# A change to a kernel

A Trainium2 kernel in raw Bass. Each change is traced through the code before it is run; then its result is given, and at the end why.

## The inputs

From the reference program:

~~~python
D_MODEL = 1024
BATCH = 1
SEQ = 256
DEPTH = 1
CTX_LEN = 256
GRID_W = 64
EPS = 1e-6
N_MOD = 6
GDN_HEADS = 8
GDN_HEAD_DIM = 128
GDN_WIDTH = GDN_HEADS * GDN_HEAD_DIM
GDN_CHUNK = 64
CONV_SIZE = 3
GLA_HEADS = 4
GLA_KEY_DIM = D_MODEL // 2
GLA_VALUE_DIM = D_MODEL
GLA_DK = GLA_KEY_DIM // GLA_HEADS
GLA_DV = GLA_VALUE_DIM // GLA_HEADS
GLA_GATE_RANK = 16
GLA_GATE_NORMALIZER = 16.0
GLA_CHUNK = 64
N_EXPERTS = 32
TOP_K = 4
D_EXPERT = D_MODEL
SWIGLU_LIMIT = 7.0
SWIGLU_ALPHA = 1.702
MOE_BLOCK = 128
IN_SPLITS = (GDN_WIDTH, GDN_WIDTH, GDN_WIDTH, GDN_WIDTH, 2 * GDN_HEADS, 2 * GDN_HEADS,
             GLA_KEY_DIM, GLA_KEY_DIM, GLA_VALUE_DIM, GLA_VALUE_DIM, 2 * GLA_GATE_RANK, 2 * D_MODEL)
D_IN = 4 * GDN_WIDTH + 4 * GDN_HEADS + 2 * GLA_KEY_DIM + 2 * GLA_VALUE_DIM + 2 * GLA_GATE_RANK + 2 * D_MODEL
F32 = jnp.float32
_first_inputs = first_inputs
_narrow_inputs = first_inputs
DEPTH_2 = 2
N_META = 16
A_HEAD_DIM = 64
A_W = D_MODEL // 2
IDX_HEADS = 8
def setup_inputs(seed=0):
    out = dict(first_inputs(seed))
    for name, value in second_inputs(seed + 1).items():
        if name != "x":
            out[name + "_2"] = value
    return out
def setup_inputs(seed=0):
    import zlib
    import numpy as np
    out = dict(_drawn_inputs(seed))
    spreads = {}
    factors = {'diff_lambda_2': 4.054}
    for name, (base, spread) in spreads.items():
        noise = np.random.default_rng([zlib.crc32(name.encode()), seed]).standard_normal(out[name].shape)
        drawn = base * np.exp(spread * noise) if base else spread * noise
        out[name] = jnp.asarray(drawn.astype(out[name].dtype))
    for name, factor in factors.items():
        out[name] = (out[name] * factor).astype(out[name].dtype)
    return out
~~~

## The kernel

This version passes the check below. Parts that the changes do not touch are left out, as marked.

~~~python
import contextlib
import math
import concourse.bass as bass
import numpy as np
from concourse import mybir
from concourse.alu_op_type import AluOpType as ALU
F32 = mybir.dt.float32
FR = mybir.dt.float32r
U32 = mybir.dt.uint32
ACT = mybir.ActivationFunctionType
AX = mybir.AxisListType
P = 128
D = 1024
KT = D // P
CTX, LAT = 256, 256
TOK = CTX + LAT
EPS = 1e-6
C = 64
NT = TOK // P
GDN_H, GLA_H = 8, 4
# ... lines 21 to 27 left out
COL_GQ, COL_GK, COL_GV, COL_RB, COL_LR, COL_GATE = 4128, 4640, 5152, 6176, 7200, 7232
# ... lines 29 to 32 left out
META = 16
# ... lines 34 to 37 left out
SLOTS = 64
# ... lines 39 to 45 left out
K_FOLD = K_SLOT + P
Q = P // 4
K_QUAD = K_FOLD + SLOTS
K_N = K_QUAD + Q
HP = P // 2
# ... lines 51 to 84 left out
        for lv in range(LEVELS - 1):
# ... lines 86 to 93 left out
    cs = np.stack([np.tile(np.cos(ang), (4, 1)), np.tile(np.sin(ang), (4, 1))], 1).astype(np.float32)
# ... lines 95 to 115 left out
    def wait(self, n=None):
# ... lines 117 to 123 left out
def stage(nc, names, held=()):
    with contextlib.ExitStack() as ctx:
        sems = [ctx.enter_context(nc.semaphore(n)) for n in names.split()]
        with nc.Block(no_gpsimd_drain=True) as block:
            yield (block, *sems)
        with nc.Block(no_gpsimd_drain=True) as block:
            every = [*sems, *held]
            @block.vector
            def _(dve):
                for s in every[0::4]:
                    dve.sem_clear(s)
            @block.scalar
            def _(act):
                for s in every[1::4]:
                    act.sem_clear(s)
            @block.tensor
            def _(pe):
                for s in every[2::4]:
                    pe.sem_clear(s)
            @block.sync
            def _(sp):
                for s in every[3::4]:
                    sp.sem_clear(s)
# ... lines 147 to 149 left out
        def _(dve):
            for s in sems[0::4]:
                dve.sem_clear(s)
        @block.scalar
        def _(act):
            for s in sems[1::4]:
                act.sem_clear(s)
        @block.tensor
        def _(pe):
            for s in sems[2::4]:
                pe.sem_clear(s)
        @block.sync
        def _(sp):
            for s in sems[3::4]:
                sp.sem_clear(s)
def rsqrt_stage(nc, tag, ps, src, tiles, n, width, ones, sq, rinv, mean_of, eps=EPS):
    with stage(nc, f"{tag}_sq {tag}_sum {tag}_var {tag}_std {tag}_inv") as (block, squared, summed, var, std, inv):
        @block.vector
        def _(dve):
            for k in range(tiles):
                dve.tensor_tensor(sq[:, k, :n], src(k), src(k), ALU.mult).then_inc(squared, 1)
            dve.wait_ge(summed, 1)
            dve.tensor_scalar(rinv, ps[:, :n], 1.0 / mean_of, eps, ALU.mult, ALU.add).then_inc(var, 1)
            dve.wait_ge(std, 1)
            dve.reciprocal(rinv, rinv).then_inc(inv, 1)
        @block.tensor
        def _(pe):
            for k in range(tiles):
                pe.wait_ge(squared, k + 1)
                ins = pe.matmul(ps[:, :n], ones, sq[:, k, :n], start=(k == 0), stop=(k == tiles - 1))
            ins.then_inc(summed, 1)
        @block.scalar
        def _(act):
            act.wait_ge(var, 1)
            act.activation(rinv, rinv, ACT.Sqrt).then_inc(std, 1)
def both_types(ctx, nc, name, shape):
    with nc.sbuf_tensor(name, shape, F32) as plain:
        pass
    return plain, ctx.enter_context(nc.sbuf_tensor(f"{name}_r", shape, FR))
class Split:
    def __init__(self, raw, lo, hi, xs):
        self.raw, self.lo, self.hi, self.xs = raw, lo, hi, xs
    @classmethod
    def alloc(cls, ctx, nc, name, n):
        raw, lo = both_types(ctx, nc, f"{name}_raw", [P, KT, 8 * P])
        hi = ctx.enter_context(nc.sbuf_tensor(f"{name}_hi", [P, RING_HI, 8 * P], FR))
        xs = ctx.enter_context(nc.sbuf_tensor(f"{name}_xs", [P, RING_HI, 2, n], FR))
        return cls(raw, lo, [hi[:, i, :] for i in range(RING_HI)], xs)
def split_project(nc, tag, ps, buf, wview, blocks, tiles, rhs, n, evac):
    cols = tiles * P
    raw, lo, hi, xs = buf.raw, buf.lo, buf.hi, buf.xs
# ... lines 201 to 203 left out
        def _(sp):
            with sp.Fori(0, blocks) as b:
                for k in range(KT):
                    sp.wait_ge(used, b * KT + (k + 1))
                    sp.dma_start(raw[:, k, :cols], wview(b, k)).then_inc(loaded[k], 16)
        @block.scalar
        def _(act):
            with act.Fori(0, blocks) as b:
                for k in range(KT):
                    act.wait_ge(loaded[k], b * 16 + 16)
                    act.wait_ge(used, b * KT + (k + 1 + KT - RING_HI))
                    act.activation(xs[:, k % RING_HI, 0, :n], rhs(b, k), ACT.Copy).then_inc(his, 1)
                    act.activation(hi[k % RING_HI][:, :cols], raw[:, k, :cols], ACT.Copy).then_inc(his, 1)
        @block.tensor
        def _(pe):
            pe.sem_inc(used, KT)
            with pe.Fori(0, blocks) as b:
                for k in range(KT):
                    pe.wait_ge(los, b * 2 * KT + 2 * (k + 1))
                    x_hi, x_lo = xs[:, k % RING_HI, 0, :n], xs[:, k % RING_HI, 1, :n]
                    for m in range(tiles):
                        w_hi = hi[k % RING_HI][:, m * P:(m + 1) * P]
                        w_lo = lo[:, k, m * P:(m + 1) * P]
                        if k == 0:
                            pe.wait_ge(taken, b * tiles + (m + 1))
                        pe.matmul(ps[m][:, :n], w_hi, x_hi, start=(k == 0), stop=False)
                        pe.matmul(ps[m][:, :n], w_hi, x_lo, start=False, stop=False)
                        ins = pe.matmul(ps[m][:, :n], w_lo, x_hi, start=False, stop=(k == KT - 1))
                        if k == KT - 1:
                            ins.then_inc(done, 1)
                    if k < KT - 1:
                        ins.then_inc(used, 1)
                pe.wait_ge(done, b * tiles + tiles)
                pe.sem_inc(used, 1)
# ... lines 238 to 262 left out
RING_HI = 4
# ... lines 264 to 266 left out
def build(nc, a, out):
    with contextlib.ExitStack() as ctx:
        def sb(name, shape, c=ctx, dt=F32):
            return c.enter_context(nc.sbuf_tensor(name, shape, dt))
        ps = Banks(ctx.enter_context(nc.psum_tensor("banks", [P, 8, 512], F32)))
        con = sb("con", [P, K_N])
        vec = sb("vec", [P, 8 * P])
        xT = sb("xT", [P, KT, LAT])
        modT = sb("modT", [P, 48, 2])
        metaT = sb("metaT", [P, KT, META])
# ... lines 277 to 297 stand in the diff
class First:
    def __init__(self, ctx, nc, hT_lo):
        def sb(name, shape, dt=F32):
            return ctx.enter_context(nc.sbuf_tensor(name, shape, dt))
        self.gcon = sb("gcon", [P, G_N])
        self.rowc = sb("rowc", [P, 2, 2 * GDN_H])
        with nc.sbuf_tensor("hot2", [32, 2 * T2], F32) as self.hot, nc.sbuf_tensor("rel2", [32, 12], F32) as self.rel:
            pass
        self.XT = sb("XT", [P, 2, 3 * P])
        with nc.sbuf_tensor("meta_tok", [META, D], F32) as self.meta:
            pass
        self.X = sb("X", [P, 2, NT, P])
# ... lines 310 to 315 stand in the diff
        self.hot_in = ctx.enter_context(nc.semaphore("ba_hot"))
        self.loaded = [ctx.enter_context(nc.semaphore(f"gdn_w{n}")) for n in range(4)]
    def load(self, sp, a, h, n):
# ... lines 319 to 325 stand in the diff
        stg = sb("stg", [P, 8, P])
        tokens = first.tokens
        allT = sb("allT", [P, KT, TOK])
# ... lines 329 to 334 stand in the diff
            (0, V_C, a["c"].rearrange("a (k p) -> (a k) p", p=P)),
# ... lines 336 to 354 left out
        mod_in = [ctx.enter_context(nc.semaphore(f"mod_in{k}")) for k in range(KT)]
        def quarter(g):
            return slice(g * Q, (g + 1) * Q)
        bmod = vec[:, V_BMOD:V_BMOD + 48]
        with stage(nc, "pre_rows pre_late pre_tok pre_con pre_t pre_late_t pre_k pre_e pre_late_e pre_tok_e mod_cs mod_latent mod_mm mod_row "
# ... lines 360 to 363 left out
            def _(sp):
                sp.dma_start(con[:, :], a["k_con"]).then_inc(con_in, 16)
                sp.dma_start(tokens[:, 0:2, :], a["ctx"].rearrange("a (t p) d -> p (a t) d", p=P)).then_inc(tok_in, 16)
                sp.dma_start(tokens[:, 2:4, :], a["x"].rearrange("a (t p) d -> p (a t) d", p=P)).then_inc(tok_in, 16)
                for k in range(KT):
                    sp.dma_start(ring[:, k, :], a["w_mod"][0][k * P:(k + 1) * P, 0:4 * 512]).then_inc(mod_in[k], 16)
                sp.dma_start(wba[:, :, :], a["w_in"][0, :, COL_BETA:COL_BETA + 32].rearrange("(k p) n -> p k n", p=P)).then_inc(wba_in, 16)
                for n in range(4):
                    first.load(sp, a, 0, n)
                for d, (al, dt) in enumerate((("a_log_f", "dt_bias_f"), ("a_log_b", "dt_bias_b"))):
                    for n, x in enumerate((al, dt)):
                        sp.dma_start(first.rowc[:, n, d * GDN_H:(d + 1) * GDN_H], a[x].broadcast_to([P, GDN_H])).then_inc(first.w_ready, 16)
                sp.dma_start(first.gcon[:, :], a["k_gdn"]).then_inc(first.w_ready, 16)
                sp.dma_start(first.hot[:, :], a["k_hot"]).then_inc(first.hot_in, 16)
                sp.dma_start(first.rel[:, :], a["rel_bias_2"]).then_inc(first.hot_in, 16)
                sp.dma_start(first.meta[:, :], a["meta_2"]).then_inc(first.hot_in, 16)
            @block.gpsimd
            def _(pool):
                pool.memset(pairs[:, :, :], 0.0).then_inc(latent, 1)
                pool.wait_ge(tok_v, KT)
                pool.tensor_copy(xT[:, :, :], allT[:, :, CTX:TOK]).then_inc(latent, 1)
            @block.scalar
            def _(act):
                for g, r, src in rows:
                    act.dma_start(stg[r:r + src.shape[0], g, :], src).then_inc(rows_in if g < 2 else late_in, 16)
                    if g == 1 and r == 16:
                        for half in range(2):
                            act.dma_start(stg[20:22, 1, half * 64:half * 64 + 64], a["diff_norm_2"]).then_inc(rows_in, 16)
                act.wait_ge(rows_v, 2)
                act.activation(cs[:, :, :], vec[:, V_C:V_C + 16].rearrange("p (s k) -> p k s", s=2), ACT.Silu)
                act.wait_ge(latent, 1)
                act.activation(pairs[:, :, 0:2], vec[:, V_C:V_C + 16].rearrange("p (s k) -> p k s", s=2), ACT.Silu).then_inc(cs_in, 1)
                act.preload_act_table(ACT.Sqrt)
                for k in range(KT):
                    act.wait_ge(tok_v, k + 1)
                    act.activation(sq[:, k, :], allT[:, k, :], ACT.Square).then_inc(squared, 1)
                act.wait_ge(var, 1)
                act.activation(rinv[:, :], rinv[:, :], ACT.Sqrt).then_inc(std, 1)
                act.wait_ge(gained, 2)
                act.wait_ge(scaled, KT)
                for k in range(KT):
                    act.activation(hT[:, k, CTX:TOK], allT[:, k, CTX:TOK], ACT.Identity, scale=gain[:, k, 0:1], bias=modT[:, k, 0:1])
# ... lines 406 to 443 left out
            def _(dve):
# ... lines 445 to 471 left out
                dve.tensor_scalar(gain[:, :, :], modT[:, KT:2 * KT, :], 1.0, None, ALU.add).then_inc(gained, 1)
                dve.wait_ge(gained, 1)
                dve.tensor_tensor(gain[:, :, :], gain[:, :, :],
                                  vec[:, V_MIX:V_MIX + KT].unsqueeze(2).broadcast_to([P, KT, 2]), ALU.mult).then_inc(gained, 1)
                dve.wait_ge(gained, 2)
# ... lines 477 to 483 stand in the diff
        def sb(name, shape):
            return ctx.enter_context(nc.sbuf_tensor(name, shape, F32))
        def sems(names):
            return [ctx.enter_context(nc.semaphore(f"gdn_{n}")) for n in names.split()]
        H2 = 2 * H
        brow = sb("brow2", [12, 2 * T2])
# ... lines 490 to 506 left out
        kT = sb("kT", [P, TOK])
        qT = sb("qT", [P, LAT])
        qg = sb("qg", [P, 2, LAT])
        att = sb("att", [P, 2, 2, P])
# ... lines 511 to 518 left out
        S = sb("S", [P, 2, 3, P])
# ... lines 520 to 523 left out
        gcon, hot, rel, meta, rowc, loaded, XT, X = first.gcon, first.hot, first.rel, first.meta, first.rowc, first.loaded, first.XT, first.X
        w_raw, w_lo, w_hi, hT_hi, hT_lo = first.w_raw, first.w_lo, first.w_hi, first.hT_hi, first.hT_lo
        w_ready, hot_in = first.w_ready, first.hot_in
# ... lines 527 to 530 left out
        def over(kind, d, h, ts=slice(0, NT)):
# ... lines 532 to 552 left out
        (k_mm, v_mm, q_mm, z_mm, k_tr, q_tr, v_tr, kT_mm, qT_mm, gram_mm, qk_mm, m_tr, x_mm, up_mm, w_mm, u_mm,
         ws_mm, su_mm, o_mm, f_tr) = sems(
            "k_mm v_mm q_mm z_mm k_tr q_tr v_tr kT_mm qT_mm gram_mm qk_mm m_tr x_mm up_mm w_mm u_mm ws_mm su_mm o_mm f_tr")
        (k_in, v_in, q_in, z_in, silu_k, silu_v, silu_q, silu_z, dec_ex, attd_ex, eg_ex, x_sb, w_sb, squared, std,
         v_sb, kT_sb, qT_sb, o_sb) = sems(
            "k_in v_in q_in z_in silu_k silu_v silu_q silu_z dec_ex attd_ex eg_ex x_sb w_sb squared std v_sb kT_sb qT_sb o_sb")
        (conv, m_v, tt_v, var_v, rin_v, k_v, q_v, on_v, vn_v, s_v, att_v, qg_v, y_v) = sems(
# ... lines 560 to 565 stand in the diff
        part = kT
        def quarter(g):
            return slice(g * Q, (g + 1) * Q)
        NL = LEVELS - 1
        K_AT = ((0, 1), (2, 3), (4,), (5,), (6,), (7,))
        def w_round(act, h, n):
            u = 4 * h + n
            act.wait_ge(loaded[n], 16 * (h + 1))
            if u >= W_HI:
                act.wait_ge((k_mm, v_mm, q_mm, z_mm)[(u - W_HI) % 4], (u - W_HI) // 4 + 1)
# ... lines 576 to 580 left out
        def project(pe, h, n, out, lo, ks):
            u = 4 * h + n
            for k in ks:
# ... lines 584 to 587 left out
                hi = w_hi[:, u % W_HI, k, :]
# ... lines 589 to 650 left out
        def qz_out(act, h):
            act.wait_ge(q_mm, h + 1)
            act.wait_ge(z_mm, h + 1)
            act.activation(padl[:, 2, 1:ROWS + 1, 1:GRID + 1], ps[6][:, 0:LAT].rearrange("p (r c) -> p r c", r=ROWS),
                           ACT.Copy).then_inc(q_in, 1)
            if h >= 3:
                act.wait_ge(y_v, h - 2)
            act.activation(za[:, h % 3, :], ps[6][:, LAT:TOK], ACT.Copy).then_inc(z_in, 1)
        (ba_sum, ba_sb, mm, on_act, on_dve, zeroed, rows, row_act, bias_mm, brow_v) = sems(
            "ba_sum ba_sb ba_mm ba_act ba_v ba_zero ba_row ba_ra ba_bias ba_brow")
        def row_of(pe, h, d, bank):
            for t in range(NT):
                ins = pe.matmul(bank[:, t * P:(t + 1) * P], la[:, t, d * H + h:d * H + h + 1].broadcast_to([P, P]),
                                gcon[:, G_INC + d * P:G_INC + (d + 1) * P], start=True, stop=True)
            ins.then_inc(rows, 1)
        def row_out(act, h, d, bank):
            act.wait_ge(rows, 2 * h + d + 1)
# ... lines 668 to 673 stand in the diff
            def gates_pe(pe):
                pe.wait_ge(wba_in, 16)
                for k in range(KT):
                    ins = pe.matmul(ps[3][quarter(k % 4), :], wba[:, k, :], hT[:, k, :], start=(k < 4), stop=(k >= 4))
                ins.then_inc(ba_sum, 1)
                pe.wait_ge(ba_sb, 1)
                for t in range(NT):
                    ins = pe.matmul(ps[0][:, t * Q:(t + 1) * Q], part[:, t * P:(t + 1) * P], con[:, K_QUAD:K_QUAD + Q], start=True, stop=True)
                ins.then_inc(mm, 1)
                project(pe, 0, 0, ps[6][:, :], 0, range(KT)).then_inc(k_mm, 1)
                pe.wait_ge(on_dve, 8)
                pe.wait_ge(w_ready, 80)
# ... lines 686 to 745 left out
            def gates_dve(dve):
# ... lines 747 to 794 left out
                for i in range(2):
                    dve.wait_ge(bias_mm, i + 1)
                    dve.tensor_copy(brow[:, i * T2:(i + 1) * T2], ps[i][0:12, 0:T2]).then_inc(brow_v, 1)
                dve.wait_ge(bias_mm, 3)
                dve.tensor_copy(metaT[:, :, :], ps[2][:, 0:KT * META].rearrange("p (k t) -> p k t", k=KT)).then_inc(brow_v, 1)
            @block.sync
            def _(sp):
                gates_sp(sp)
                for h in range(2, H):
                    for n, used in enumerate((k_mm, v_mm, q_mm, z_mm)):
                        sp.wait_ge(used, h)
                        first.load(sp, a, h, n)
                    i = 2 * (h - 2)
# ... lines 808 to 813 stand in the diff
                    for d in range(2):
# ... lines 815 to 828 left out
                for s in range(-1, H + 1):
                    if s == 0:
                        pe.wait_ge(brow_v, 3)
                    if live(s):
# ... lines 833 to 841 left out
                        for lv in range(1, LEVELS):
# ... lines 843 to 874 left out
                            for d in range(2):
                                pe.wait_ge(x_sb, 2 * NL * s + 2 * (lv - 1) + d + 1)
                                if last:
                                    for t in range(NT):
                                        at0 = (t // 2 + 1) * P + d * HP
# ... lines 880 to 882 left out
                                else:
                                    for t, g, b in TILES:
                                        at0 = t * (P + HP) + HP + g * HP
# ... lines 886 to 892 left out
                    if live(s):
                        for d in range(2):
# ... lines 895 to 901 left out
                            for t in range(NT):
# ... lines 903 to 908 stand in the diff
                            if n == 2 and live(s) and live(s + 2):
                                pe.wait_ge(row_act, 2 * (s + 2) + 2)
                            for t in range(lo, NT):
                                ins = pe.transpose(ps[b][:, (t - lo) * P:(t - lo + 1) * P], acc[:, n, t * P:(t + 1) * P], ident)
# ... lines 913 to 915 left out
                    for i in range(KT):
# ... lines 917 to 920 left out
                        if live(s):
                            if i in (0, 2, 4):
# ... lines 923 to 928 stand in the diff
                            ins = pe.transpose(ps[4][:, t * P:(t + 1) * P], ktok[:, t, :], ident)
                        ins.then_inc(kT_mm, 1)
                        pe.wait_ge(q_v, s + 2)
                        for t in range(2):
                            ins = pe.transpose(ps[7][:, t * P:(t + 1) * P], qtok[:, t, :], ident)
# ... lines 934 to 1057 left out
            def _(dve):
# ... lines 1059 to 1062 left out
                for s in range(-1, H + 1):
                    if live(s):
                        for lv in range(LEVELS):
# ... lines 1066 to 1078 left out
                            if lv == 0:
# ... lines 1080 to 1088 left out
                                for d in range(2):
                                    dve.tensor_tensor(qg[:, d, :], qT[:, :], eg[:, d, :], ALU.mult).then_inc(qg_v, 1)
                            if live(s + 1):
                                taps(dve, c, s + 1, shares[lv], shares[lv + 1])
                            if lv == NL and live(s + 2):
                                w_rest(dve, s + 2, 1)
# ... lines 1095 to 1101 stand in the diff
                    def new_rows(i):
                        if live(s):
# ... lines 1104 to 1123 left out
                    if live(s + 1) or live(s - 1):
# ... lines 1125 to 1128 left out
                            dve.tensor_scalar(nstd[:, 4:6], nsum[:, 4:6], float(P), P * EPS, ALU.mult, ALU.add)
                            ins = dve.tensor_scalar(nstd[:, 0:4], nsum[:, 0:4], EPS, None, ALU.add)
# ... lines 1131 to 1136 stand in the diff
                    if live(s + 2) and live(s):
                        w_rest(dve, s + 2, 2)
# ... lines 1139 to 1160 left out
                    if live(s - 1):
                        dve.wait_ge(f_tr, s)
# ... lines 1163 to 1168 stand in the diff
            def _(pool):
                gates_pool(pool)
                for s in range(-1, H - 1):
                    h = s + 1
                    pool.wait_ge(row_act, 2 * h + 2)
# ... lines 1174 to 1196 left out
                    if s < 0:
                        pool.wait_ge(on_act, 7)
                        pool.wait_ge(on_dve, 12)
# ... lines 1200 to 1207 left out
                        pool.tensor_tensor(kd[:, d, :, :], ktok[:, :, :], over(EREST, d, h), ALU.mult).then_inc(kd_p, 1)
        clear_all(nc, (k_mm, v_mm, q_mm, z_mm, k_tr, q_tr, v_tr, kT_mm, qT_mm, gram_mm, qk_mm, m_tr, x_mm, up_mm, w_mm, u_mm,
# ... lines 1210 to 1218 stand in the diff
    DV = 2 * P
# ... lines 1220 to 1243 stand in the diff
        otok = sb("lotok", [P, 2, DV])
# ... lines 1245 to 1251 stand in the diff
        def load_mod(sp, u):
            g, half = 4 + u // 2, u % 2
            sp.dma_start(mod_ring[:, u % 3], a["w_mod"][0][half * 4 * P:(half + 1) * 4 * P, g * 512:(g + 1) * 512]
# ... lines 1255 to 1300 stand in the diff
                def late(*units):
                    for u in units:
                        sp.wait_ge(mod_v, KT // 2 * (u - 2))
                        load_mod(sp, u)
                for u in range(3):
                    load_mod(sp, u)
                load_head(sp, 1)
                late(3, 4, 5)
                for h in range(GLA_H - 2):
                    sp.wait_ge(rb_mm, 2 * h + 2)
                    load_head(sp, h + 2)
                    late(*range(6 + 4 * h, 10 + 4 * h))
                late(14, 15)
# ... lines 1314 to 1325 stand in the diff
                        pe.wait_ge(z_v, 2 * h + 1)
                        for k in range(KT):
                            ins = pe.matmul(ps[6][:, 0:LAT], w[:, k, 0:P], hT[:, k, CTX:], start=(k == 0), stop=(k == KT - 1))
                        ins.then_inc(q_mm, 1)
                    elif part == 2:
                        pe.wait_ge(z_v, 2 * h + 2)
                        for k in range(KT):
                            ins = pe.matmul(ps[7][:, :], w[:, k, P:2 * P], hT[:, k, :], start=(k == 0), stop=(k == KT - 1))
# ... lines 1334 to 1430 left out
            def _(dve):
# ... lines 1432 to 1546 left out
                def norm(h, part):
# ... lines 1548 to 1553 left out
                    elif part == 1:
                        dve.wait_ge(sq_a, h + 1)
                        dve.tensor_scalar(oinv[:, :], osum[:, :], 1.0 / DV, EPS, ALU.mult, ALU.add).then_inc(var_v, 1)
                    elif part == 2:
                        dve.wait_ge(std_a, h + 1)
                        dve.reciprocal(oinv[:, :], oinv[:, :]).then_inc(inv_v, 1)
                        dve.wait_ge(inv_v, h + 1)
                        dve.tensor_tensor(otok[:, :, :], otok[:, :, :], oinv[:, :].unsqueeze(2).broadcast_to([P, 2, DV]),
                                          ALU.mult).then_inc(n_v, 1)
                    else:
                        dve.wait_ge(turn_mm, h + 1)
                        dve.wait_ge(silu_a, 2 * h + 2)
                        for e in range(2):
# ... lines 1567 to 1572 stand in the diff
                    for i in range(8):
                        if i < 7:
# ... lines 1575 to 1581 left out
                        elif i == 1:
                            dve.wait_ge(mod_mm, 1)
                            for n in range(2):
                                dve.tensor_copy(mod_ring[:, 0, n, :], ps[6 + n][:, :]).then_inc(mod_sb, 1)
                        elif i == 4:
                            dve.wait_ge(mod_mm, 2)
# ... lines 1588 to 1593 left out
            def _(act):
# ... lines 1595 to 1601 left out
                for h in range(GLA_H):
# ... lines 1603 to 1614 left out
                    for e in range(2):
                        act.wait_ge(rb_mm, 2 * h + e + 1)
                        if h >= 2:
                            act.wait_ge(y_v, h - 1)
                        act.activation(rb[:, h % 2, e, :], ps[6 + e][:, 0:LAT], ACT.Silu).then_inc(silu_a, 1)
                for h in range(GLA_H - 2, GLA_H):
                    root(h)
class Units:
    def __init__(self, ctx, nc, a):
        self.order = stream_order()
        self.w_gu, self.w_down = a["w_gu"][0], a["w_down"][0]
        self.raw = [ctx.enter_context(nc.sbuf_tensor(f"moe_raw{u}", [P, 16 * P], F32, side="right")) for u in range(EARLY_UNITS)]
        self.wr = ctx.enter_context(nc.sbuf_tensor("wr", [P, KT, E_N], F32, side="right"))
        self.br = ctx.enter_context(nc.sbuf_tensor("br", [P, E_N], F32, side="right"))
        self.wr_in = ctx.enter_context(nc.semaphore("r_w"))
        self.loaded = [ctx.enter_context(nc.semaphore(f"unit_in{u}")) for u in range(UNITS)]
    def load(self, sp, n):
        ph, e, q = self.order[n]
        w = self.w_down[e, q * 2 * P:(q + 1) * 2 * P, :] if ph == "d" else \
# ... lines 1634 to 1640 stand in the diff
    at_u = {key: n for n, key in enumerate(U)}
    done_b = {key: n for n, key in enumerate(BLOCKS)}
    phases = ("gate", "outa", "outb", "outm")
    xk = {(ph, k): p * KT + k for p, ph in enumerate(phases) for k in range(KT)}
    with contextlib.ExitStack() as ctx:
# ... lines 1646 to 1652 stand in the diff
        yb = sb("y_b", [P, KT, LAT])
        loads = " ".join(f"mg_in{u}" for u in range(RING))
        with stage(nc, "mg_his mg_los mg_used mg_xhi mg_xlo mg_done mg_taken mg_gated mg_yb " + loads) as \
                (block, his, los, used, x_hi, x_lo, done, taken, gated, yb_v, *loaded):
            def x_of(ph, k):
                return {"gate": hT[:, k, CTX:], "outa": yaT[:, k, :], "outb": ybT[:, k, :], "outm": y[:, k, :]}[ph]
# ... lines 1659 to 1663 left out
            def _(sp):
                for n, (ph, h, k) in enumerate(U):
                    if n >= RING:
                        sp.wait_ge(used, n - RING + 1)
                    w = {"gate": a["w_in"][0][:, COL_GATE:], "outa": a["w_out_a"][0], "outb": a["w_out_b"][0], "outm": a["w_out"][0]}[ph]
                    sp.dma_start(raw[n % RING][:, :], w[k * P:(k + 1) * P, h * W:(h + 1) * W]).then_inc(loaded[n % RING], 16)
                sp.dma_start(units.wr[:, :, :], a["w_router"][0].rearrange("(k p) n -> p k n", p=P)).then_inc(units.wr_in, 16)
                sp.dma_start(units.br[:, :], a["b_router"].broadcast_to([P, E_N])).then_inc(units.wr_in, 16)
                for n in range(EARLY_UNITS):
                    units.load(sp, n)
# ... lines 1674 to 1789 left out
        self.eng, self.sem, self.item, self.per, self.n = eng, sem, item, per, 0
# ... lines 1791 to 1796 left out
UNITS, OVER_UNITS, LATE_UNITS, EARLY_UNITS = 18, 12, 3, 6
# ... lines 1798 to 1808 left out
def experts(nc, a, ps, con, vec, xT, modT, ident, ones, units):
    RMAX = LAT // SLOTS
    NJ = RMAX * E_N
    order, raw, loaded = units.order, units.raw, units.loaded
    place = {unit: n for n, unit in enumerate(order)}
    w_gu, w_down = a["w_gu"][0], a["w_down"][0]
    with contextlib.ExitStack() as ctx:
        def sb(name, shape, dt=F32):
            return ctx.enter_context(nc.sbuf_tensor(name, shape, dt))
# ... lines 1818 to 1823 left out
        with contextlib.ExitStack() as early:
            def tmp(name, shape, dt=F32):
                return early.enter_context(nc.sbuf_tensor(name, shape, dt))
# ... lines 1827 to 1896 left out
        with stage(nc, names, held=[*loaded, wr_in]) as (block, hot, gath, x_out, used, gu_out, turned, t_free, glu, clip,
                                               sig, act_ready, slots, s_out, y_out, bd_in,
                                               r_squared, norm_sum, r_var, r_std, h_ready, logits, h_tok, exps, ranks, h_act,
                                               gate_t, on_dve, scat, o_hot, o_gath, o_x_out,
                                               o_used, o_gu_out, o_turned, o_t_free, o_glu, o_sig, o_act_ready,
                                               o_gcol, o_gt_mm, o_gt_out, o_y_out, o_sc_mm, o_added, o_act_v, o_squared, o_summed, o_var, o_settled, out_act,
# ... lines 1903 to 2244 left out
            def _(sp):
                sp.dma_start(bd, a["b_down"][0]).then_inc(bd_in, 16)
                for n in range(EARLY_UNITS, UNITS - LATE_UNITS):
                    units.load(sp, n)
                sp.wait_ge(on_dve, marks["end"])
                for n in range(UNITS - LATE_UNITS, UNITS):
                    units.load(sp, n)
                for n in range(UNITS, len(order)):
                    sp.wait_ge(used, n - UNITS + 1)
                    units.load(sp, n)
                some = flag_of(sp)
                sp.wait_ge(res, KT)
                further_sp(sp, some)
# ... lines 2258 to 2394 left out
QA, KA, VA, QI, QB, KB, VB, QC, KC, VC, GC = 0, 4, 8, 12, 16, 18, 20, 22, 24, 26, 28
# ... lines 2396 to 2415 left out
    first = l < DEPTH2 - 1
# ... lines 2417 to 2420 left out
    t, br, _, ms = group
# ... lines 2422 to 2461 left out
    exp_n, run = {}, 0
# ... lines 2463 to 2471 left out
    part = table([(l, i, h) for l in range(DEPTH2) for i, g in enumerate(GR[l]) for h in range(len(passes(g)))])
# ... lines 2473 to 2499 left out
        def sb(name, shape, dt=F32, c=ctx):
            return c.enter_context(nc.sbuf_tensor(name, shape, dt))
        hT = sb("h2", [P, KT, T2])
        big = sb("big2", [P, 4 * KT, T2])
        cat = sb("cat", [P, KT, T2])
        cs = sb("cs2", [P, 2, T2])
# ... lines 2506 to 2511 left out
        hi = [sb(f"w2_hi{u}", [P, UNIT2], FR) for u in range(HI2)]
# ... lines 2513 to 2516 left out
        at0 = sb("ret_at0", [META, 4, T2])
# ... lines 2518 to 2543 left out
        spare = [flat[:, VA * T2 + i * 512:VA * T2 + (i + 1) * 512] for i in range(4)] + \
            [flat[:, VB * T2:VB * T2 + 512], flat[:, VC * T2:VC * T2 + 512]]
        sq, fin = big[:, 0:KT, 0:LAT], big[:, KT:2 * KT, 0:LAT]
# ... lines 2547 to 3509 left out
~~~

## The check

Each version is built for the chip and then run in the instruction-level simulator with its race detector on. The run must end, and the outputs must be finite and agree with the reference within bounds. A version can fail by a data race, a semaphore race, a deadlock, NaN or inf, wrong values, a read of memory that it has not written, or a refusal by the build. The simulator fills memory that was never written with NaN and refuses most reads of bytes that still belong to an earlier tile. The race detector takes semaphore waits and drains, with what follows from them, as order. Queue order serves between TensorE's matmuls and transposes, except in the row-tile case below; on another engine it does not order a compute instruction's write after an earlier compute instruction's read, whatever the distance. It also counts as data races, when nothing orders them, two engines on one PSUM bank and 32-partition quadrant, reads included; two matmuls from different row tiles of one tiling mode into one bank and quadrant; and two Pool instructions in which different Q7 cores both read or both write the same 16 partitions, the cores being counted from each operand's start partition. A wait on an engine's compute instruction covers its earlier compute instructions. Most reads of SBUF or PSUM bytes last written under another tensor's name are refused, padding included.

## Change 1, to the kernel above

~~~diff
--- before.py
+++ after.py
@@ -277,21 +277,26 @@
         cs = sb("cs", [P, KT, 2])
         rows_stored = ctx.enter_context(nc.semaphore("bias_rows_stored"))
         wba_in = ctx.enter_context(nc.semaphore("wba_in"))
+        lr_in = ctx.enter_context(nc.semaphore("lr_in"))
+        head0_in = ctx.enter_context(nc.semaphore("gla_w0"))
         ident, ones = con[:, K_ID:K_ID + P], con[:, K_ONE:K_ONE + P]
         ring = ctx.enter_context(contextlib.ExitStack())
         with contextlib.ExitStack() as mix:
             hT, hT_lo = both_types(mix, nc, "hT", [P, KT, TOK])
             wba = sb("wba", [P, KT, 32], mix)
-            pairs = sb("mod_cs32", [P, KT, Q], mix)
+            wg = sb("wg", [3 * 16, GLA_H * P], mix)
+            with nc.sbuf_tensor("lrT", [3 * 16, TOK], F32) as lrT:
+                pass
+            spare = sb("mg_spare", [P, TOK], mix, FR)
             yaT = sb("yaT", [P, GDN_H, LAT], mix)
             with contextlib.ExitStack() as early:
                 first = First(early, nc, hT_lo)
-                prepare(nc, a, ps, con, vec, xT, modT, cs, pairs, hT, wba, wba_in, first, ident, ones)
-                gdn(nc, a, ps, con, vec, hT, yaT, metaT, wba, wba_in, first, rows_stored, ident, ones)
+                prepare(nc, a, ps, con, vec, xT, modT, cs, hT, wba, wba_in, first, ident, ones)
+                gdn(nc, a, ps, con, vec, hT, yaT, metaT, wba, wba_in, wg, lrT, lr_in, head0_in, first, rows_stored, ident, ones)
             ybT = sb("ybT", [P, KT, LAT], mix)
-            gla(nc, a, ps, con, vec, hT, ybT, modT, cs, ident, ones)
+            gla(nc, a, ps, con, vec, hT, ybT, modT, cs, wg, lrT, lr_in, first.head0, head0_in, ident, ones)
             units = Units(ring, nc, a)
-            merge(nc, a, ps, hT, yaT, ybT, xT, modT, units)
+            merge(nc, a, ps, hT, yaT, ybT, xT, modT, spare, units)
         experts(nc, a, ps, con, vec, xT, modT, ident, ones, units)
         ring.close()
         second(nc, a, ps, con, vec, xT, metaT, rows_stored, ident, ones, out)
@@ -310,6 +315,8 @@
         with nc.sbuf_tensor("tokens", [P, NT, D], F32) as self.tokens:
             pass
         self.hT_hi, self.hT_lo = sb("hT_hi", [P, KT, TOK], FR), hT_lo
+        with nc.sbuf_tensor("lw0", [P, KT, 6 * P], F32) as self.head0:
+            pass
         self.w_raw, self.w_lo = both_types(ctx, nc, "gdn_w", [P, 4, KT, P])
         self.w_hi = sb("gdn_w_hi", [P, W_HI, KT, P], FR)
         self.w_ready = ctx.enter_context(nc.semaphore("ba_w"))
@@ -319,7 +326,7 @@
         col = (COL_K, COL_V, COL_Q, COL_ZA)[n] + h * P
         sp.dma_start(self.w_raw[:, n, :, :], a["w_in"][0, :, col:col + P].rearrange("(k p) n -> p k n", p=P)).then_inc(self.loaded[n], 16)
 W_HI = 3
-def prepare(nc, a, ps, con, vec, xT, modT, cs, pairs, hT, wba, wba_in, first, ident, ones):
+def prepare(nc, a, ps, con, vec, xT, modT, cs, hT, wba, wba_in, first, ident, ones):
     with contextlib.ExitStack() as ctx:
         def sb(name, shape):
             return ctx.enter_context(nc.sbuf_tensor(name, shape, F32))
@@ -329,6 +336,7 @@
         sq = hT
         rinv = sb("rinv", [P, TOK])
         gain = sb("gain", [P, KT, 2])
+        pairs = sb("mod_cs32", [P, KT, Q])
         ring = sb("ring_mod", [P, KT, 4 * 512])
         sums = sb("mod_sums", [P, 512])
         rows = [
@@ -477,7 +485,7 @@
                 dve.wait_ge(scaled, KT)
                 for k in range(KT):
                     dve.tensor_scalar(hT[:, k, 0:CTX], allT[:, k, 0:CTX], gain[:, k, 1:2], modT[:, k, 1:2], ALU.mult, ALU.add)
-def gdn(nc, a, ps, con, vec, hT, yaT, metaT, wba, wba_in, first, rows_stored, ident, ones):
+def gdn(nc, a, ps, con, vec, hT, yaT, metaT, wba, wba_in, wg, lrT, lr_in, head0_in, first, rows_stored, ident, ones):
     w_in = a["w_in"]
     H = GDN_H
     with contextlib.ExitStack() as ctx:
@@ -560,6 +568,7 @@
             "conv m_v tt_v var_v rin_v k_v q_v on_v vn_v s_v att_v qg_v y_v")
         (dec_p, attd_p, inc_p, eye_p, vb_p, kbg_p, kd_p, diag_a) = sems("dec_p attd_p inc_p eye_p vb_p kbg_p kd_p diag_a")
         w_hi_a, w_lo_v, h_hi_a, h_lo_v = sems("w_hi_a w_lo_v h_hi_a h_lo_v")
+        h_back, lr_sum, lr_sb, lr_mm = sems("h_back lr_sum lr_sb lr_mm")
         c = Count(None, conv)
         def live(h):
             return 0 <= h < H
@@ -668,6 +677,10 @@
             act.activation(grow[:, d * H + h, :], bank[:, :], ACT.Copy).then_inc(row_act, 1)
         with nc.Block(no_gpsimd_drain=True) as block:
             def gates_sp(sp):
+                sp.wait_ge(ba_sum, 1)
+                sp.dma_start(wba[:, :, :], w_in[0, :, COL_LR:COL_LR + 32].rearrange("(k p) n -> p k n", p=P)).then_inc(lr_in, 16)
+                sp.dma_start(wg[0:16, :], a["gla_gate_w_f"][0]).then_inc(lr_in, 16)
+                sp.dma_start(wg[32:48, :], a["gla_gate_w_b"][0]).then_inc(lr_in, 16)
                 for n, used in enumerate((k_mm, v_mm, q_mm, z_mm)):
                     sp.wait_ge(used, 1)
                     first.load(sp, a, 1, n)
@@ -808,6 +821,8 @@
                     sp.wait_ge(brow_v, 2)
                     sp.dma_start(a["bias_rows"][:, i:i + 2, :].rearrange("p h s -> h p s"),
                                  brow[i:i + 2, :].unsqueeze(1).broadcast_to([2, P, 2 * T2])).then_inc(rows_stored, 16)
+                sp.wait_ge(z_mm, H)
+                load_head0(sp, w_in, first.head0, head0_in)
             @block.tensor
             def _(pe):
                 def step_ws(s, i):
@@ -903,6 +918,12 @@
                                 ins = pe.matmul(ps[2 + d][:, t * P:(t + 1) * P], Tt[:, d, t, :], vb[:, d, t, :],
                                                 start=(t == 0), stop=True, skip_group_check=True)
                             ins.then_inc(u_mm, 1)
+                    if s == H - 1:
+                        pe.wait_ge(lr_in, 48)
+                        pe.wait_ge(h_back, KT)
+                        for k in range(KT):
+                            ins = pe.matmul(ps[4][quarter(k % 4), :], wba[:, k, :], hT[:, k, :], start=(k < 4), stop=(k >= 4))
+                        ins.then_inc(lr_sum, 1)
                     if live(s + 1):
                         for n, b, tr, ready, lo in ((0, 4, k_tr, silu_k, 0), (2, 7, q_tr, silu_q, 2), (1, 5, v_tr, silu_v, 0)):
                             pe.wait_ge(ready, s + 2)
@@ -923,6 +944,11 @@
                                 step_up(s, i // 2)
                             elif i in (1, 3, 5):
                                 step_ws(s, i // 2 + 1)
+                    if s == H - 1:
+                        pe.wait_ge(lr_sb, 1)
+                        for d in range(2):
+                            pe.matmul(ps[5 + d][32 * d:32 * d + 16, :], con[:, K_QUAD + d * 16:K_QUAD + (d + 1) * 16], part[:, :],
+                                      start=True, stop=True).then_inc(lr_mm, 1)
                     if live(s + 1):
                         pe.wait_ge(k_v, s + 2)
                         for t in range(NT):
@@ -1095,7 +1121,7 @@
                             if s == H - 1:
                                 dve.wait_ge(z_mm, H)
                                 for k in ((lv,) if lv < LEVELS - 1 else range(lv, KT)):
-                                    dve.tensor_tensor(hT[:, k, :], hT_lo[:, k, :], hT_hi[:, k, :], ALU.add)
+                                    dve.tensor_tensor(hT[:, k, :], hT_lo[:, k, :], hT_hi[:, k, :], ALU.add).then_inc(h_back, 1)
                     elif s < 0:
                         for n in range(1, 3):
                             w_rest(dve, 1, n)
@@ -1131,6 +1157,9 @@
                         ins.then_inc(var_v, 1)
                     new_state(1)
                     new_rows(2)
+                    if s == H - 1:
+                        dve.wait_ge(lr_sum, 1)
+                        dve.tensor_copy(part[:, :], ps[4][:, :]).then_inc(lr_sb, 1)
                     if live(s + 1) or live(s - 1):
                         dve.wait_ge(std, s + 2)
                         dve.reciprocal(nrin[:, :], nstd[:, :]).then_inc(rin_v, 1)
@@ -1163,6 +1192,10 @@
                         dve.wait_ge(silu_z, s)
                         dve.scalar_tensor_tensor(yaT[:, s - 1, :], ps[0][:, LAT:TOK], vec[:, V_GDNN:V_GDNN + 1], za[:, (s - 1) % 3, :],
                                                  ALU.mult, ALU.mult).then_inc(y_v, 1)
+                    if s == H - 1:
+                        for d in range(2):
+                            dve.wait_ge(lr_mm, d + 1)
+                            dve.tensor_copy(lrT[32 * d:32 * d + 16, :], ps[5 + d][32 * d:32 * d + 16, :])
                     if live(s + 3):
                         w_rest(dve, s + 3, 0)
             @block.gpsimd
@@ -1210,9 +1243,13 @@
                        ws_mm, su_mm, o_mm, f_tr, k_in, v_in, q_in, z_in, silu_k, silu_v, silu_q, silu_z, dec_ex, attd_ex, eg_ex,
                        x_sb, w_sb, squared, std, v_sb, kT_sb, qT_sb, o_sb, conv, m_v, tt_v, var_v, rin_v, k_v, q_v, on_v,
                        vn_v, s_v, att_v, qg_v, y_v, dec_p, attd_p, inc_p, eye_p, vb_p, kbg_p, kd_p, diag_a, *loaded, w_hi_a, w_lo_v, h_hi_a, h_lo_v,
-                       ba_sum, ba_sb, mm, on_act, on_dve, zeroed, rows, row_act, bias_mm, brow_v, w_ready, hot_in))
+                       ba_sum, ba_sb, mm, on_act, on_dve, zeroed, rows, row_act, bias_mm, brow_v, w_ready, hot_in,
+                       h_back, lr_sum, lr_sb, lr_mm))
 CONV_OPS = 3 * 9 + 2 * 3
-def gla(nc, a, ps, con, vec, hT, ybT, modT, cs, ident, ones):
+def load_head0(sp, w_in, w, head0_in):
+    for at0, width, col in ((0, P, COL_GQ), (P, P, COL_GK), (2 * P, 2 * P, COL_GV), (4 * P, 2 * P, COL_RB)):
+        sp.dma_start(w[:, :, at0:at0 + width], w_in[0, :, col:col + width].rearrange("(k p) n -> p k n", p=P)).then_inc(head0_in, 16)
+def gla(nc, a, ps, con, vec, hT, ybT, modT, cs, wg, lrT, lr_in, head0, head0_in, ident, ones):
     w_in = a["w_in"]
     NC = TOK // C
     LC = CTX // C
@@ -1220,24 +1257,23 @@
     with contextlib.ExitStack() as ctx:
         def sb(name, shape):
             return ctx.enter_context(nc.sbuf_tensor(name, shape, F32))
-        wlr = sb("wlr", [P, KT, 32])
-        wg = sb("wg", [16, 2, GLA_H * P])
-        lrT = sb("lrT", [16, 2, TOK])
-        keep = sb("keep", [P, TOK])
-        wh = sb("wh", [P, 2, KT, 6 * P])
-        qT = sb("lqT", [P, LAT])
-        kT = sb("lkT", [P, TOK])
-        v = sb("lv", [P, 2, NT, DV])
-        rb = sb("rb", [P, 2, 2, LAT])
         z = sb("lz", [P, 2, TOK])
         lns = sb("lns", [P, 2, TOK])
         cum = sb("cum", [P, 2, NC, C])
+        keep = sb("keep", [P, TOK])
+        kT = sb("lkT", [P, TOK])
+        qT = sb("lqT", [P, LAT])
+        tot = sb("ltot", [P, NC])
+        gl = sb("lgl", [P, 2, 2, NC])
+        sb("lpad", [P, 224 - 5 * NC])
+        sb("lw0_held", [P, KT, 6 * P])
+        wh = [head0, sb("wh1", [P, KT, 6 * P])]
+        v = sb("lv", [P, 2, NT, DV])
+        rb = sb("rb", [P, 2, 2, LAT])
         e1 = sb("le1", [P, 2, LC, C])
         e2 = sb("le2", [P, 2, LC, C])
         e3 = sb("le3", [P, 2, 2, LC, C])
         e4 = sb("le4", [P, 2, NC, C])
-        gl = sb("lgl", [P, 2, 2, NC])
-        tot = sb("ltot", [P, NC])
         kd = sb("lkd", [P, 2, NT, P])
         att = sb("latt", [P, 2, 2, P])
         S = sb("lS", [P, 2, DV])
@@ -1245,7 +1281,7 @@
         sq = sb("lsq", [P, 2, DV])
         osum = sb("losum", [P, 2])
         oinv = sb("loinv", [P, 2])
-        loaded = [ctx.enter_context(nc.semaphore(f"gla_w{p}")) for p in range(2)]
+        loaded = [head0_in, ctx.enter_context(nc.semaphore("gla_w1"))]
         mod_ring = sb("mod_ring", [P, 3, KT // 2, 512])
         mod_sum = sb("mod_sum", [P, 8, 512])
         mod_in = [ctx.enter_context(nc.semaphore(f"mod_late{p}")) for p in range(3)]
@@ -1255,46 +1291,18 @@
                          .rearrange("(k p) n -> p k n", p=P)).then_inc(mod_in[u % 3], 16)
         def load_head(sp, h):
             for at0, width, col in ((0, P, COL_GQ), (P, P, COL_GK), (2 * P, DV, COL_GV), (4 * P, DV, COL_RB)):
-                sp.dma_start(wh[:, h % 2, :, at0:at0 + width], w_in[0, :, h * width + col:(h + 1) * width + col]
+                sp.dma_start(wh[h % 2][:, :, at0:at0 + width], w_in[0, :, h * width + col:(h + 1) * width + col]
                              .rearrange("(k p) n -> p k n", p=P)).then_inc(loaded[h % 2], 16)
-        part = sq[:, :, :].rearrange("p e t -> p (e t)")
-        with stage(nc, "lr_w lr_sum lr_sb lr_mm lr_v") as (block, w_ready, lr_sum, lr_sb, mm, on_dve):
-            @block.sync
-            def _(sp):
-                sp.dma_start(wlr[:, :, :], w_in[0, :, COL_LR:COL_LR + 32].rearrange("(k p) n -> p k n", p=P)).then_inc(w_ready, 16)
-                sp.dma_start(wg[:, 0, :], a["gla_gate_w_f"][0]).then_inc(w_ready, 16)
-                sp.dma_start(wg[:, 1, :], a["gla_gate_w_b"][0]).then_inc(w_ready, 16)
-                load_head(sp, 0)
-            @block.tensor
-            def _(pe):
-                pe.wait_ge(w_ready, 48)
-                for k in range(KT):
-                    ins = pe.matmul(ps[2][k % 4 * Q:(k % 4 + 1) * Q, :], wlr[:, k, :], hT[:, k, :], start=(k < 4), stop=(k >= 4))
-                ins.then_inc(lr_sum, 1)
-                pe.wait_ge(lr_sb, 1)
-                for d in range(2):
-                    pe.matmul(ps[d][0:16, :], con[:, K_QUAD + d * 16:K_QUAD + (d + 1) * 16], part, start=True, stop=True).then_inc(mm, 1)
-            @block.vector
-            def _(dve):
-                dve.memset(att[:, :, :, :], 0.0)
-                dve.memset(keep[:, :], 1.0).then_inc(on_dve, 1)
-                dve.wait_ge(on_dve, 1)
-                dve.memset(keep[:, :].rearrange("p (c i) -> p c i", i=C)[:, :, 0:1], 0.0)
-                dve.wait_ge(lr_sum, 1)
-                dve.tensor_copy(part, ps[2][:, :]).then_inc(lr_sb, 1)
-                for d in range(2):
-                    dve.wait_ge(mm, d + 1)
-                    dve.tensor_copy(lrT[:, d, :], ps[d][0:16, :])
         steps = [[(0, 0), (0, 1), (1, 0), (1, 1), (2, 0), (2, 1), (3, 0), (3, 1)],
                  [(1, 1), (1, 0), (0, 1), (0, 0), (3, 1), (3, 0), (2, 1), (2, 0)]]
         with stage(nc, "gla_gate_mm gla_q_mm gla_k_mm gla_v_mm gla_rb_mm gla_gram_mm gla_tr_mm gla_up0 gla_up1 gla_o_mm gla_turn_mm "
                        "gla_z_v gla_lns_v gla_zm_v gla_q_v gla_one_v gla_k_v gla_dz_v gla_z16_v gla_scan_v gla_tot_v gla_rev_v "
                        "gla_cum_v gla_vv gla_diff_v gla_e_v gla_kd_v gla_att_v gla_s0 gla_s1 gla_o_v gla_sq_a gla_var_v gla_inv_v "
-                       "gla_n_v gla_y_v gla_exp_a gla_ln_a gla_ex_a gla_silu_a gla_std_a gla_mod_v gla_mod_mm gla_mod_sb", held=loaded + mod_in) as \
+                       "gla_n_v gla_y_v gla_exp_a gla_ln_a gla_ex_a gla_silu_a gla_std_a gla_mod_v gla_mod_mm gla_mod_sb gla_kept", held=loaded + mod_in + [lr_in]) as \
                 (block, gate_mm, q_mm, k_mm, v_mm, rb_mm, gram_mm, tr_mm, up0, up1, o_mm, turn_mm,
                  z_v, lns_v, zm_v, q_v, one_v, k_v, dz_v, z16_v, scan_v, tot_v, rev_v,
                  cum_v, v_v, diff_v, e_v, kd_v, att_v, s0, s1, o_v, sq_a, var_v, inv_v,
-                 n_v, y_v, exp_a, ln_a, ex_a, silu_a, std_a, mod_v, mod_mm, mod_sb):
+                 n_v, y_v, exp_a, ln_a, ex_a, silu_a, std_a, mod_v, mod_mm, mod_sb, kept):
             ups, ss = (up0, up1), (s0, s1)
             @block.sync
             def _(sp):
@@ -1314,12 +1322,12 @@
             @block.tensor
             def _(pe):
                 def project(h, part):
-                    w = wh[:, h % 2, :, :]
+                    w = wh[h % 2]
                     if part == 0:
                         for d in range(2):
                             if h:
                                 pe.wait_ge(silu_a, 2 * (h - 1) + d + 1)
-                            pe.matmul(ps[6 + d][:, :], wg[:, d, h * P:(h + 1) * P], lrT[:, d, :],
+                            pe.matmul(ps[6 + d][:, :], wg[32 * d:32 * d + 16, h * P:(h + 1) * P], lrT[32 * d:32 * d + 16, :],
                                       start=True, stop=True).then_inc(gate_mm, 1)
                     elif part == 1:
                         pe.wait_ge(loaded[h % 2], 64 * (h // 2 + 1))
@@ -1567,6 +1575,10 @@
                             ins = dve.scalar_tensor_tensor(ybT[:, 2 * h + e, :], ps[4][:, e * LAT:(e + 1) * LAT],
                                                            vec[:, V_GLAN + e:V_GLAN + e + 1], rb[:, h % 2, e, :], ALU.mult, ALU.mult)
                         ins.then_inc(y_v, 1)
+                dve.memset(att[:, :, :, :], 0.0)
+                dve.memset(keep[:, :], 1.0).then_inc(kept, 1)
+                dve.wait_ge(kept, 1)
+                dve.memset(keep[:, :].rearrange("p (c i) -> p c i", i=C)[:, :, 0:1], 0.0)
                 for part in range(8):
                     decay(0, part)
                 for h in range(GLA_H):
@@ -1634,7 +1646,7 @@
             self.w_gu[e, q * 2 * P:(q + 1) * 2 * P, (ph == "u") * D:(ph == "u") * D + D]
         sp.dma_start(self.raw[n % UNITS][:, :].rearrange("p (k n) -> p k n", k=2),
                      w.rearrange("(k p) n -> p k n", p=P)).then_inc(self.loaded[n % UNITS], 16)
-def merge(nc, a, ps, hT, yaT, ybT, xT, modT, units):
+def merge(nc, a, ps, hT, yaT, ybT, xT, modT, spare, units):
     W, RING, HIS = 4 * P, 12, 8
     BLOCKS = [("gate", h) for h in range(4)] + [(ph, h) for ph in ("outa", "outb", "outm") for h in range(2)]
     U = [(ph, h, k) for ph, h in BLOCKS for k in range(KT)]
@@ -1646,7 +1658,7 @@
         def sb(name, shape, dt=F32):
             return ctx.enter_context(nc.sbuf_tensor(name, shape, dt))
         raw, rest = zip(*(both_types(ctx, nc, f"mg_raw{u}", [P, W]) for u in range(RING)))
-        hi = [sb(f"mg_hi{u}", [P, W], FR) for u in range(HIS)]
+        hi = [sb(f"mg_hi{u}", [P, W], FR) for u in range(HIS - 1)] + [spare]
         xs = [sb(f"mg_xs{i}", [P, KT, 2, LAT], FR) for i in range(2)]
         ga = sb("gate_ab", [P, 2 * KT, LAT])
         y = sb("y_mix", [P, KT, LAT])
~~~

### Trace

1. Hunks in order.
- build: adds semaphores `lr_in`, `head0_in`; `pairs` leaves `mix`; adds `wg` [48, 512], `lrT` [48, 512] (freed at once) and `spare` [P, 512] FR over it.
- First: `lw0` [P, 8, 768] F32, freed at once, placed where `gdn_w` begins.
- prepare: `pairs` becomes local.
- gdn: semaphores `h_back lr_sum lr_sb lr_mm`; `gates_sp` reloads `wba` and loads `wg`; SP loads head 0 after `z_mm`.
- gdn PE at s = 7: eight matmuls into `ps[4]`, then two into `ps[5][0:16]` and `ps[6][32:48]`.
- gdn DVE at s = 7: `h_back` increments, copy `ps[4]` to `part` (`kT`), copies to `lrT`.
- `clear_all` gains four semaphores.
- gla: allocations reordered, `lpad`, `lw0_held`; the `lr_*` stage is removed; gate matmuls read partitions 0:16 and 32:48; memsets move; `kept` is added.
- merge: `hi[7]` is `spare`.

2. `wba` reload. Can it overwrite the beta weights early? `sp.wait_ge(ba_sum, 1)` follows the eight matmuls of `gates_pe` that read `wba`, with the increment on the last. Three DMAs give 48, and `pe.wait_ge(lr_in, 48)` takes the full count. `lr_in` is cleared through `held` of the gla stage. `wg` and `lrT` rows 16:32 are never written, and the printed reads take only 0:16 and 32:48.

3. `lw0` over the weight buffers. `lw0` is 8·768·4 = 24576 bytes per partition. `w_raw`/`w_lo` is 4·8·128·4 = 16384 bytes, `w_hi` 3·8·128·4 = 12288. So `lw0` covers `gdn_w` and slots 0 and 1 of `w_hi`. The last units are u = 28..31 (k, v, q, z of head 7), in slots 1, 2, 0, 1. `sp.wait_ge(z_mm, H)` is on a matmul. The Trainium skill, "TensorE: Matmul & The Clock Gate", states that matmuls start and end in program order, so earlier projections are covered. `qz_out` shows q and z sharing `ps[6]` with separate semaphores; which is issued last lies in lines left out. ACT and DVE work on `w_raw` and `w_hi` precedes the matmuls that consume it. Closed as far as printed.

4. Does `lw0_held` land on `lw0`'s address? Before it in First: `gcon` (G_N, not printed), `rowc` 128 bytes, `XT` 3072, `X` 4096, lines left out, `hT_hi` 16384. Before it in gla: `ybT` 8192, `z`, `lns`, `cum` 4096 each, `keep` 2048, `kT` 2048, `qT` 1024, `tot` 32, `gl` 128, `lpad` (224 − 40)·4 = 736. The total is 8192 + 12288 + 5120 + 896 = 26496. The printed First part is 128 + 3072 + 4096 + 16384 = 23680, leaving 2816 bytes = 704 floats for `gcon` and the omitted lines, which is 5.5·128. The match cannot be confirmed, but the number is of the form constants take. Reads and the head-2 reload both use the name `head0`, so the name rule holds.

5. `h_back` count. DVE at s = 7 runs k = lv for lv < LEVELS − 1, then `range(LEVELS-1, 8)`: eight increments in all for any LEVELS up to 8. PE waits for `KT` = 8 after its level loop and `u_mm`. DVE's increments lie in its level loop, ahead of anything that needs `lr_sum`. `z_mm` ≥ 8 was already awaited there. No cycle is visible.

6. `ps[4]` written at s = 7. Among the printed lines the other users are the `k_tr` transposes and the `kT_mm` transposes, both under `live(s + 1)`, so these last write it at s = 6. The last read of what they wrote is ACT's copy behind `kT_sb`, which PE must have awaited for the gram matmul of head 7 before the levels of s = 7. Other uses of bank 4 in the level loop are left out. The four quarters use `start=(k < 4)`; the Trainium skill, "PSUM — Partial Sum Buffer", says the first matmul clears bits only in the quadrants it writes, so the four groups are independent. K is 128 for all, so they are column tiles.

7. DVE copy into `part` = `kT`. It waits `lr_sum` ≥ 1, a PE matmul issued after the s = 7 levels, which covers PE's earlier reads of `kT`. Head 8 is not live, so no later ACT write of `kT` comes. DVE or Pool readers of `kT` are not printed; `kd` uses `ktok`. The printed neighbours on DVE, the `nstd` ops and the reciprocal, touch other tensors.

8. Matmuls into `ps[5][0:16]` and `ps[6][32:48]`. They wait `lr_sb`. Among the printed uses, bank 5 last held `v_tr` of head 7 at s = 6, read by ACT behind `v_sb`, which feeds `vb` and thus the `u_mm` matmuls earlier in s = 7. Bank 6 was read by `qz_out` for head 7: q feeds the convolution and so precedes; the `za` copy follows it on ACT, and later ACT increments such as `x_sb` at s = 7, awaited by PE, cover it. Whether `step_ws`, `step_up` or the level loop use banks 5 and 6 is left out. Output start 32 is a legal column tile; the stationary operand is [128, 16], the moving one 512 wide.

9. `lrT` copies. Each waits `lr_mm` ≥ d + 1; input and output start on the same partition, 0 or 32. They carry no increment, as in the removed stage; the block end, `clear_all` and the new block separate them from the gla reads. At s = 8 PE uses `ps[0]` for `f_tr`; other banks there are not printed.

10. `head0_in`. Four DMAs give 64; gla waits `64 * (h // 2 + 1)`: 64 at h = 0, 128 at h = 2 after `load_head(sp, 2)` behind `rb_mm` ≥ 2. It is absent from gdn's `clear_all`, and is cleared through `held`. The DMA may be in flight at the gla start, but it writes only the reserved range, provided step 4 matches.

11. Gate matmuls. d = 0 uses rows 0:16, d = 1 rows 32:48: different row tiles, but banks 6 and 7 differ. Does a neighbouring matmul into the same bank race? The others there have K = 128, another tiling mode, and `silu_a` and `z_v` waits precede. Both operands start at the same partition.

12. Removed stage. Lost waits: `w_ready` (now `lr_in`, awaited in gdn), `lr_*` (moved), and the barrier after the memsets. The final strided `memset` of `keep` now has no increment and is followed by `decay(0, 0)` on DVE. Is its reader ordered? A wait on a later DVE instruction covers it; the decay chain has `z_v`, `lns_v`, `zm_v`, `z16_v` before `scan_v`, passing through ACT exp and ln, so the scan plausibly follows such a wait; those lines are left out. The same cover applies to `att`, whose memset is also covered by `dve.wait_ge(kept, 1)`.

13. `spare`. Its 2048 bytes equal `hi`'s [P, 512] FR. It aliases `lrT`, last read in gla; merge writes it under its own name before reading, in lines left out. Mix grows by 2048 + 2048 − 1024 = 3072 bytes; gdn's total cannot be formed. `pairs` moving keeps prepare at +4096, also not summable; merge loses one 2048 buffer.

14. Weighing. No printed line shows a certain fault. Open points rest on omitted lines: banks 4 to 6 in s = 7, the `lw0` offset and space. The riskiest new access is the PE write to `ps[4]` at s = 7 with the head-0 DMA over `gdn_w` next; the latter is closed by `sp.wait_ge(z_mm, H)`, the former by PE's waits on DVE's `tt_v`, in lines left out. The forecast is a pass, with a data race as the likeliest alternative.

Verdict before the run: it passes the check (chance of passing: 57 in 100).

### Result

The version failed with a data race.

~~~text
RaceCondition: Single-core race (core 0)
WRITE(wh1) without proper synchronization with prior op READ(brow2) that updates bias_rows_stored to 96, but this WRITE only waited on bias_rows_stored >= 0. Both are SDMA packets (numbered per (queue, engine) ring, over the whole run, in the order their producers registered them): prior is packets on HWDGE queue of SP (qSPDynamicHW) engines 0,1 (#60 on engine 0); current is packets on HWDGE queue of SP (qSPDynamicHW) engines 0,1,2,3,4,5,6,7,8,9,10,11,12,13,14,15 (#68 on engine 0): the two DMAs spray these bytes over their engines differently (or the simulator does not know which engine moves  [cut]
Prior Instruction I-462 :  SP DMACopy wait:S[gdn_ba_brow]>=2 out=[dt.float32@bias_rows_set+5440:[[544, 2], [6528, 128], [1, 544]]] in=[dt.float32@brow2_set+5440:[[544, 2], [0, 128], [1, 544]]] queue=qSPDynamicHW mode=Copy oob_is_err=True cce_op=AluOpType.bypass single_packet=False ant_dge_precooked=True  update:S[bias_rows_stored]+=16
Current Instruction I-6836 :  SP DMACopy out=[dt.float32@wh1_set:[[6144, 128], [768, 8], [1, 128]]] in=[dt.float32@in_w_in_set+4256:[[9280, 128], [1187840, 8], [1, 128]]] queue=qSPDynamicHW mode=Copy oob_is_err=True cce_op=AluOpType.bypass single_packet=False ant_dge_precooked=True  update:S[gla_w1]+=16
~~~

## Trying a fix

The message says that the load of `wh1` (prior wait level 0) may write `brow2` before the bias store I-462 has read it. That store raises `bias_rows_stored` to 96, so it is the sixth, offset 5440 = 10 · 544. It is issued after SP's last weight load of gdn. Counted from `gdn_w`, `wh1` spans bytes 24576 to 49152 if `lw0_held` matches; `brow2` likely starts at 28672. The removed `lr_*` stage issued its loads after that store and awaited 48, which likely covered its read through the rings. Moving them into `gates_sp` puts them before it, and `load_head0` is not awaited in gdn. A repair must await all six stores. The end of gdn's SP stream serves best: its block end then covers every later writer. The message is cut at the spraying of engines.

~~~diff
--- before.py
+++ after.py
@@ -823,4 +823,5 @@
                                  brow[i:i + 2, :].unsqueeze(1).broadcast_to([2, P, 2 * T2])).then_inc(rows_stored, 16)
                 sp.wait_ge(z_mm, H)
+                sp.wait_ge(rows_stored, 16 * (H - 2))
                 load_head0(sp, w_in, first.head0, head0_in)
             @block.tensor
~~~

Six stores of 16 give 96, so the wait needs every one of them, and both `load_head0` and the later `wh1` load follow it on SP. The stores depend only on `brow_v` and earlier loads, so no cycle arises. `rows_stored` is absent from gdn's `clear_all`. The remaining risk is a second fault hidden so far: the offset of `lw0_held`, the memsets of `keep` and `att`, or `mg_spare`. The arithmetic and printed waits favour a pass. Chance of passing: 77 in 100.

The patched version passed the check.

The run confirms that awaiting `rows_stored` at 96 removes the race; the patched version was not run on a chip. It cures the fault with more order than needed: by the try's offsets `lw0` ends at 24576, below `brow2` at 28672, so the wait could follow `load_head0`; that overlap is given up. "Must await all six" is too strong: only the last store lacks a later awaited weight load.

## Why change 1 failed

The Trainium skill, "DMA: Bandwidth & Descriptors", states that nothing orders DMAs across engines and that a later descriptor's completion on one engine's queue implies only earlier reads there. Before the change, `pe.wait_ge(w_ready, 48)` took the full count of the 128-partition `wlr` load, which SP issued behind the last store and which also runs on the store's engines 0 and 1. So the store's reads were over before the next stage issued `load_head(sp, 1)`. The change leaves no such wait: the message puts the `wh1` load on engines 0 to 15, and by the page's swizzle engine 2 can write the bytes of `brow2` (partitions 10 and 11) that engines 0 and 1 have yet to read. A chip has the same unordered pair and could store weights into `bias_rows`; whether timing exposes it is not run.

The trace in hindsight. Step 12 went wrong: "Lost waits: `w_ready` (now `lr_in`, awaited in gdn)". It treated `w_ready` as guarding only the three loads it counted, and did not ask which earlier SP DMAs that wait also covered.

No step visited `wh1` or `rows_stored`, although the store stands as context directly above `sp.wait_ge(z_mm, H)` and the semaphore is handed on to `second`. Step 4 had the offsets: adding 24576 to 26496 gives the start of `wh1`, and `brow2` is gdn's first printed allocation after `w_hi`. `load_head(sp, 1)` is printed with no wait on an earlier phase in front of it.

Step 4's "lines left out" between `X` and `hT_hi` is false: the diff prints them, and `tokens` is freed at once. Step 14 called the PE write to `ps[4]` the riskiest new access and forecast a pass, without weighing `load_head(sp, 1)` against the `brow` stores. The trace named no second fault, and the patched version showed none.

To carry over. When a stage between two phases is removed or its loads move earlier, list the DMAs of the first phase that no wait covers at its end. A wait covers a DMA if it takes that DMA's own full count, or the full count of a later DMA that is queued behind it on every ring it uses. Then check whether anything in the next phase writes the bytes that an uncovered DMA reads, or reads or writes the bytes that it writes.
